# A change to a kernel

A Trainium2 kernel in raw Bass. Each change is traced through the code before it is run; then its result is given, and at the end why.

## The inputs

From the reference program:

~~~python
D_MODEL = 1024
BATCH = 1
SEQ = 256
DEPTH = 2
PLE_DIM = 256
N_MIXERS = 2
N_EVEN = (DEPTH + 1) // 2
N_ODD = DEPTH // 2
DH = 64
N_HEADS = D_MODEL // (2 * DH)
QK_WIDTH = N_HEADS * 2 * DH
V_WIDTH = N_HEADS * 2 * DH
QKV_WIDTH = 2 * QK_WIDTH + V_WIDTH
ATTN_SCALE = 1.0 / math.sqrt(DH)
ROPE_THETA = 10000.0
Q_BLOCK = 128
POOL_WINDOWS = (2, 4, 8, 16)
N_GROUPS = len(POOL_WINDOWS)
GROUP_W = D_MODEL // N_GROUPS
D_FF = 2816
N_EXPERTS = 8
TOP_K = 2
D_FF_EXPERT = 3584
RMS_EPS = 1e-6
kernel_name = "hybrid_diffattn_pool_moe_ple"
_drawn_inputs = setup_inputs
def setup_inputs(seed: int = 0) -> dict:
    key = jax.random.key(seed)
    ks = iter(jax.random.split(key, 40))
    f32 = jnp.float32
    def w(shape, fan_in):
        return jax.random.normal(next(ks), shape, f32) * (fan_in ** -0.5)
    def gain(shape):
        return 1.0 + 0.02 * jax.random.normal(next(ks), shape, f32)
    return {
        "x": jax.random.normal(next(ks), (BATCH, SEQ, D_MODEL), f32),
        "p": jax.random.normal(next(ks), (DEPTH, BATCH, SEQ, PLE_DIM), f32),
        "norm_mix": gain((DEPTH, D_MODEL)),
        "norm_ffn": gain((DEPTH, D_MODEL)),
        "norm_ple": gain((DEPTH, D_MODEL)),
        "attn_w_qkv": w((N_EVEN, D_MODEL, QKV_WIDTH), D_MODEL),
        "attn_w_o": w((N_EVEN, V_WIDTH, D_MODEL), V_WIDTH),
        "attn_q_norm": gain((N_EVEN, DH)),
        "attn_k_norm": gain((N_EVEN, DH)),
        "attn_lambda_q1": 0.1 * jax.random.normal(next(ks), (N_EVEN, DH), f32),
        "attn_lambda_k1": 0.1 * jax.random.normal(next(ks), (N_EVEN, DH), f32),
        "attn_lambda_q2": 0.1 * jax.random.normal(next(ks), (N_EVEN, DH), f32),
        "attn_lambda_k2": 0.1 * jax.random.normal(next(ks), (N_EVEN, DH), f32),
        "attn_subln": gain((N_EVEN, 2 * DH)),
        "pool_w": w((N_ODD, N_GROUPS, GROUP_W, GROUP_W), GROUP_W),
        "pool_b": 0.02 * jax.random.normal(next(ks), (N_ODD, N_GROUPS, GROUP_W), f32),
        "pool_scale": 1.0 + 0.1 * jax.random.normal(next(ks), (N_ODD, D_MODEL), f32),
        "ffn_w_gate": w((N_EVEN, D_MODEL, D_FF), D_MODEL),
        "ffn_w_up": w((N_EVEN, D_MODEL, D_FF), D_MODEL),
        "ffn_w_down": w((N_EVEN, D_FF, D_MODEL), D_FF),
        "moe_router": w((N_ODD, D_MODEL, N_EXPERTS), D_MODEL),
        "moe_w_gate": w((N_ODD, N_EXPERTS, D_MODEL, D_FF_EXPERT), D_MODEL),
        "moe_w_up": w((N_ODD, N_EXPERTS, D_MODEL, D_FF_EXPERT), D_MODEL),
        "moe_w_down": w((N_ODD, N_EXPERTS, D_FF_EXPERT, D_MODEL), D_FF_EXPERT),
        "ple_w_proj": w((DEPTH, PLE_DIM, D_MODEL), PLE_DIM),
        "ple_w_gate": w((DEPTH, D_MODEL, D_MODEL), D_MODEL),
    }
def setup_inputs(seed=0):
    import zlib
    import numpy as np
    out = dict(_drawn_inputs(seed))
    spreads = {}
    factors = {'norm_ple': 200.0,
     'attn_q_norm': 2.793,
     'attn_lambda_q1': 2.957,
     'attn_lambda_k1': 6.682,
     'attn_subln': 3.013,
     'pool_b': 19.354,
     'norm_ffn': 3.566,
     'attn_lambda_k2': 3.128,
     'pool_scale': 3.483}
    for name, (base, spread) in spreads.items():
        noise = np.random.default_rng([zlib.crc32(name.encode()), seed]).standard_normal(out[name].shape)
        drawn = base * np.exp(spread * noise) if base else spread * noise
        out[name] = __import__('jax').numpy.asarray(drawn.astype(out[name].dtype))
    for name, factor in factors.items():
        out[name] = (out[name] * factor).astype(out[name].dtype)
    return out
~~~

## The kernel

This version passes the check below. Parts that the changes do not touch are left out, as marked.

~~~python
from contextlib import ExitStack
import concourse.bass as bass
from concourse import mybir
F32 = mybir.dt.float32
BF16 = mybir.dt.bfloat16
F32R = mybir.dt.float32r
I32 = mybir.dt.int32
U32 = mybir.dt.uint32
ALU = mybir.AluOpType
ACT = mybir.ActivationFunctionType
AX_X = mybir.AxisListType.X
P = 128
SEQ = 256
TT = SEQ // P
D = 1024
KD = D // P
DH = 64
HEADS = D // (2 * DH)
SUB = 2 * HEADS
NE = 8
FF = 2816
FE = 3584
PLE = 256
EPS = 1e-6
LAM_INIT = 0.2
SCALE = DH ** -0.5
MASKED = -1e30
UNIT = 2048
RAW = 7
SPLIT = 3
AHEAD = 2
U_QKV = 0
U_WO = 12
SHARED = range(2, 16)
U_FFN = 16
JF = FF // 256
U_PLE0 = U_FFN + 3 * JF
U_POOL = U_PLE0 + 5
U_MOE = U_POOL + 1
FB = FE // 512
PER_EXPERT = 6 * FB
U_TURN = U_MOE + PER_EXPERT - 2
EXTRA = 3
U_WIDE = U_TURN - RAW - EXTRA
SLOTS = P
def trunk(nc, dram):
    ctx = ExitStack()
    with ctx:
        def sb(name, shape, dt=F32):
            return ctx.enter_context(nc.sbuf_tensor(name, shape, dt))
        def sem(name):
            return ctx.enter_context(nc.semaphore(name))
# ... lines 53 to 55 left out
        resid = sb("resid", [P, TT, D])
        xs = sb("xs", [P, TT, D])
# ... lines 58 to 72 left out
        before = sb("before", [P, P], BF16)
# ... lines 74 to 83 left out
        mean_sq = sb("mean_sq", [P, 96])
        rstd = sb("rstd", [P, 96])
# ... lines 86 to 104 left out
        ps = ctx.enter_context(nc.psum_tensor("ps", [P, 8, 512], F32))
# ... lines 106 to 122 left out
        hidden = tmp[:, 0:512]
        silu = tmp[:, 512:1024]
        sig = [tmp[:, 1024:1536], tmp[:, 1536:2048]]
        landed = [sem(f"landed{i}") for i in range(RAW)]
        extra_landed = [sem(f"extra_landed{i}") for i in range(EXTRA)]
        (hi_ready, lo_ready, shared_ready, unit_used,
         x_landed, p_landed, gain_landed0, gain_landed1, small_landed, scale_landed, bias_landed, consts_ready,
         dve_chain, pool_chain, tile0_used, counts_inverted, bands_ready, mixer_scaled,
         p_transposed, p_hi_ready, p_lo_ready,
         squares_ready, mean_ready, rstd_ready, xs_ready, xs_transposed, xt_hi_ready, xt_lo_ready,
         resid_ready, block_copied,
         rope_g_ready, qk_squares, qk_mean, qk_rstd, qk_normed, qk_half, qk_rotated, qk_transposed, qk_t_copied,
         lam_summed, lam_exp, lam_ready,
# ... lines 136 to 139 left out
         pooled, pool_hi, pool_lo,
         router_hi_ready, router_lo_ready, routed, logits_t_ready, logits_ready, gap_ready, gap_exp, mask_ready, counted, more_ready,
         rows_hi, rows_lo, rows_lo0,
         pick_ready, gathered, xe_hi_ready, xe_lo_ready, pick_transposed, pick_t_copied,
         y_hi_ready, y_lo_ready, scattered, added, stored) = (sem(n) for n in """
         hi_ready lo_ready shared_ready unit_used
         x_landed p_landed gain_landed0 gain_landed1 small_landed scale_landed bias_landed consts_ready
         dve_chain pool_chain tile0_used counts_inverted bands_ready mixer_scaled
         p_transposed p_hi_ready p_lo_ready
         squares_ready mean_ready rstd_ready xs_ready xs_transposed xt_hi_ready xt_lo_ready
         resid_ready block_copied
         rope_g_ready qk_squares qk_mean qk_rstd qk_normed qk_half qk_rotated qk_transposed qk_t_copied
         lam_summed lam_exp lam_ready
# ... lines 153 to 156 left out
         pooled pool_hi pool_lo
         router_hi_ready router_lo_ready routed logits_t_ready logits_ready gap_ready gap_exp mask_ready counted more_ready
         rows_hi rows_lo rows_lo0
         pick_ready gathered xe_hi_ready xe_lo_ready pick_transposed pick_t_copied
         y_hi_ready y_lo_ready scattered added stored""".split())
        gain_landed = [gain_landed0, gain_landed1]
        def in_wide(u):
            return U_WIDE <= u < U_WIDE + EXTRA
        def ring(u):
            return u if u < U_WIDE else u - EXTRA
        def raw_slot(u):
            if in_wide(u):
                at = (2 * D, 4 * D, 0)[u - U_WIDE]
                return wide[:, at:at + UNIT]
            return raw[:, ring(u) % RAW, :]
        def load_wait(eng, u, k=0):
            if in_wide(u):
                eng.wait_ge(extra_landed[u - U_WIDE], 16)
            else:
                eng.wait_ge(landed[ring(u) % RAW], 16 * (ring(u) // RAW + 1) + 16 * (PER_EXPERT // RAW) * k)
        def split_hi(u, k=0):
            load_wait(nc.scalar, u, k)
            if u == U_POOL:
                nc.scalar.wait_ge(mixer_scaled, 2)
            if u >= SPLIT:
                nc.scalar.wait_ge(unit_used, u - SPLIT + 1 + PER_EXPERT * k)
            nc.scalar.activation(w_hi[:, u % SPLIT, :], raw_slot(u), ACT.Copy).then_inc(hi_ready, 1)
        def split_lo(u, k=0):
            nc.vector.wait_ge(hi_ready, u + 1 + PER_EXPERT * k)
            n = UNIT // 2 if u in SHARED else UNIT
            nc.vector.tensor_tensor(w_lo[:, u % SPLIT, 0:n], raw_slot(u)[:, 0:n], w_hi[:, u % SPLIT, 0:n].bitcast(F32),
                                    ALU.subtract).then_inc(lo_ready, 1)
        def share_lo(u):
            nc.gpsimd.wait_ge(hi_ready, u + 1)
            n = UNIT // 2
            nc.gpsimd.tensor_tensor(w_lo[:, u % SPLIT, n:], raw_slot(u)[:, n:], w_hi[:, u % SPLIT, n:].bitcast(F32),
                                    ALU.subtract).then_inc(shared_ready, 1)
        def split_wait(eng, u, k=0):
            eng.wait_ge(lo_ready, u + 1 + PER_EXPERT * k)
            if u in SHARED:
                eng.wait_ge(shared_ready, u - SHARED[0] + 1)
        def load(eng, u, view, k=0):
            dst = raw_slot(u).rearrange("p (c n) -> p c n", c=view.shape[1])
            if in_wide(u):
                eng.dma_start(dst, view).then_inc(extra_landed[u - U_WIDE], 16)
                return
            if u >= RAW:
                before_it = ring(u) - RAW
                split_wait(eng, before_it if before_it < U_WIDE else before_it + EXTRA, k)
            eng.dma_start(dst, view).then_inc(landed[ring(u) % RAW], 16)
        def product(out, x, w, first, last):
            nc.tensor.matmul(out, x[0], w[0], start=first, stop=False)
            nc.tensor.matmul(out, x[0], w[1], start=False, stop=False)
            return nc.tensor.matmul(out, x[1], w[0], start=False, stop=last)
        def weights(u, c, n0, n, width):
            at = c * width + n0
            return w_hi[:, u % SPLIT, at:at + n], w_lo[:, u % SPLIT, at:at + n]
        def acts(c, tt):
            at = c * SEQ + tt * P
            return a_hi[:, at:at + P], a_lo[:, at:at + P]
        block = ctx.enter_context(nc.Block())
        @block.sync
        def _(sp):
            def chunks(w, c0, c, n0, n):
                return w.rearrange("(c p) n -> p c n", p=P)[:, c0:c0 + c, n0:n0 + n]
            sp.dma_start(resid[:, :, :], dram["x"][0].rearrange("(t p) d -> p t d", p=P)).then_inc(x_landed, 16)
            sp.dma_start(gain_bc[0], dram["norm_mix"][0].partition_broadcast(P)).then_inc(gain_landed0, 16)
            u = U_QKV
            for nb in range(6):
                for half in range(2):
                    load(sp, u, chunks(dram["attn_w_qkv"][0], 4 * half, 4, 512 * nb, 512))
                    u += 1
            def load_gain(n):
                if n >= 3:
                    sp.wait_ge(xs_ready, 4 * (n - 1))
                name = ("norm_mix", "norm_ffn", "norm_ple")[n % 3]
                sp.dma_start(gain_bc[n % 2], dram[name][n // 3].partition_broadcast(P)).then_inc(gain_landed[n % 2], 16)
            for nb in range(2):
                for half in range(2):
# ... lines 236 to 238 left out
            for j in range(JF):
                if j == 2:
                    sp.wait_ge(o_transposed, 4)
                    load_gain(1)
                    load_gain(2)
                    sp.dma_start(scale_bc, dram["pool_scale"][0].partition_broadcast(P)).then_inc(scale_landed, 16)
                    sp.dma_start(bias_row, dram["pool_b"][0].rearrange("g e -> (g e)").unsqueeze(0)).then_inc(bias_landed, 16)
                if j == 5:
                    load_gain(3)
# ... lines 248 to 255 left out
            def load_ple(layer, u, k=0):
                load(sp, u, chunks(dram["ple_w_proj"][layer], 0, 2, 0, D), k)
                for n in range(4):
                    load(sp, u + 1 + n, chunks(dram["ple_w_gate"][layer], 4 * (n % 2), 4, 512 * (n // 2), 512), k)
# ... lines 260 to 262 left out
            def expert_rows(w, e, c0, c, n0, n):
                m = w.rearrange("e (c p) n -> e p c n", p=P)[bass.ds(e, 1), :, c0:c0 + c, n0:n0 + n]
                return m.rearrange("a p c n -> (a p) c n")
            def expert_units(e, e_before, u, first=False):
                units = []
                for f in range(FB):
                    views = [expert_rows(w, e, 4 * half, 4, 512 * f, 512) for w in (ge, ue) for half in range(2)]
                    if f or not first:
                        views += [expert_rows(de, e if f else e_before, 4 * ((f - 1) % FB) + 2 * half, 2, 0, D)
                                  for half in range(2)]
                    units += [(u + n, view) for n, view in enumerate(views)]
                    u += len(views)
                return units
            def load_expert(e, e_before, k):
                for u, view in expert_units(e, e_before, U_TURN):
                    load(sp, u, view, k)
# ... lines 279 to 306 left out
            for n in range(4):
                half, tt = n // 2, n % 2
                sp.wait_ge(resid_ready, 4 * 4 + n + 1)
                cols = slice(512 * half, 512 * half + 512)
                sp.dma_start(out[:, tt, cols], resid[:, tt, cols]).then_inc(stored, 16)
            sp.wait_ge(stored, 64)
        def dense_group(j):
            return U_FFN if j == 0 else U_FFN - 1 + 3 * j
        def dense_down(j):
            return U_PLE0 - 1 if j == JF - 1 else dense_group(j + 1) + 2
        def turn_unit(t0, f):
            return U_TURN + PER_EXPERT * (t0 - 1) + 6 * f + (2 if t0 == 0 and f == 0 else 0)
        XT_OF = {0: 0, 1: 1, 2: 2, 4: 3, 5: 4}
        NORM_BANKS = {n: (3, 4, 5, 6) if n == 5 else (4, 5, 6, 7) for n in XT_OF}
        PROJ_BANKS = ((0, 1, 2, 3), (0, 1, 2, 7))
        GATE_BANKS = ((4, 5, 6, 7), (3, 4, 5, 6))
        MEANS_AT = (3, 4, 7, 8)
        ROTATE_AT = (4, 5, 8, 9)
        WO_BANKS = ((1, 4), (2, 5))
        BUFS = 3
        RESID_TILE = {1: (3, 4), 2: (2, 4), 3: (3, 4), 4: (2, 4)}
        xs_flat = xs[:, :, :].rearrange("p t n -> p (t n)")
        def quarter(a, tt, b):
            return a[:, :].rearrange("p (c s) -> p c s", c=KD)[:, 4 * b:4 * b + 4, tt * P:(tt + 1) * P]
        def bank4(bank):
            return ps[:, bank, :].rearrange("p (c s) -> p c s", c=4)
        def pool_half(y, a, g):
            return (y if g < 2 else a)[:, 512 * (g % 2):512 * (g % 2) + 512]
        HEAD_TILES = TT * HEADS
        def keys_of(i):
            return P * (i // HEADS + 1)
        @block.tensor
        def _(pe):
            def unit(u, k=0):
                split_wait(pe, u, k)
            def transpose_norm(n):
                k = XT_OF[n]
                for q in range(4):
                    tt, b = q // 2, q % 2
                    pe.wait_ge(xs_ready, 4 * n + q + 1)
                    for c in range(4):
                        last = nc.tensor.transpose(ps[:, NORM_BANKS[n][q], c * P:(c + 1) * P],
                                                   xs[:, tt, (4 * b + c) * P:(4 * b + c + 1) * P], ident[:, :])
                    last.then_inc(xs_transposed, 1)
            def tile512(u, half, bank, tt):
                for c in range(4):
                    last = product(ps[:, bank, :], acts(4 * half + c, tt), weights(u, c, 0, 512, 512),
                                   half == 0 and c == 0, half == 1 and c == 3)
                return last
            def block512(u, half, banks, k=0, norm=None, early=False):
                unit(u, k)
                for tt in range(TT):
                    if norm is not None:
                        pe.wait_ge(xt_lo_ready, 4 * XT_OF[norm] + 2 * tt + half + 1)
                    last = tile512(u, half, banks[tt], tt)
                    if early and tt == 0:
                        last.then_inc(tile0_used, 1)
                last.then_inc(unit_used, 1)
            def project(layer, tt, u):
                for half in range(2):
                    for c in range(2):
                        at = c * SEQ + tt * P
                        last = product(ps[:, PROJ_BANKS[layer][2 * tt + half], :],
                                       (p_t_hi[:, layer, at:at + P], p_t_lo[:, layer, at:at + P]),
                                       weights(u, c, 512 * half, 512, D), c == 0, c == 1)
                return last
            def gates(layer, u, k=0):
                for n in range(4):
                    half = n // 2
                    block512(u + n, n % 2, GATE_BANKS[layer][2 * half:2 * half + 2], k,
                             norm=3 * layer + 2 if n < 2 else None, early=n == 3)
            def transpose_qk(s):
                pe.wait_ge(qk_rotated, 2 * (s + 1))
                pe.wait_ge(block_copied, 8)
                for pair in range(4):
                    if s == 1:
                        pe.wait_ge(qk_t_copied, pair + 1)
                    for h in (2 * pair, 2 * pair + 1):
                        for tt in range(TT):
                            at = (h % 2) * SEQ + tt * P
                            last = nc.tensor.transpose(ps[:, 4 + pair, at:at + P],
                                                       qkv[:, tt, s * D + h * P:s * D + (h + 1) * P], ident[:, :])
                    last.then_inc(qk_transposed, 1)
            pe.wait_ge(consts_ready, 1)
            transpose_norm(0)
            for nb in range(6):
# ... lines 393 to 400 left out
                if nb == 1:
                    pe.wait_ge(xt_lo_ready, 4)
                    pe.wait_ge(p_landed, 32)
                    for layer in range(2):
                        for c in range(2):
# ... lines 406 to 412 left out
            def score(i, c):
                qt, h, nk = i // HEADS, i % HEADS, keys_of(i)
                at, rows = 256 * c, slice(DH * c, DH * c + DH)
                nc.tensor.matmul(ps[:, i % BUFS, at:at + nk], q_t[rows, h, qt * P:(qt + 1) * P],
                                 qkv[rows, 0:qt + 1, h * P:(h + 1) * P], start=True, stop=False)
                return nc.tensor.matmul(ps[:, i % BUFS, at + nk - P:at + nk], ident[:, :], causal[:, :],
                                        start=False, stop=True)
# ... lines 420 to 475 left out
            def transpose_hidden(g, k=0):
                pe.wait_ge(hidden_ready, g + 1 + FB * k)
                if g:
                    pe.wait_ge(ht_lo_ready, g + FB * k)
                for n in range(4):
                    src = (n % 2) * 256 + (n // 2) * P if g < JF else n * P
                    last = nc.tensor.transpose(ps[:, 2, n * P:(n + 1) * P], hidden[:, src:src + P], ident[:, :])
                last.then_inc(hidden_transposed, 1)
# ... lines 484 to 578 left out
            def gather(t0, k=0):
                pe.wait_ge(pick_ready, t0 + 1 + k)
                if t0 >= 2:
                    pe.wait_ge(added, 4 * (t0 - 1 + k))
                for c in range(KD):
                    for tt in range(TT):
                        last = nc.tensor.matmul(ps[:, 5 + c // 4, (c % 4) * P:(c % 4 + 1) * P],
                                                xs[:, tt, c * P:(c + 1) * P],
                                                pick[:, tt * SLOTS:(tt + 1) * SLOTS], start=tt == 0, stop=tt == TT - 1)
                    if c % 4 == 3:
                        last.then_inc(gathered, 1)
            def scatter(q, t, k=0):
                pe.wait_ge(y_lo_ready, t + 1 + k)
                pe.wait_ge(pick_t_copied, t + 1 + k)
                if q < 2:
                    pe.wait_ge(xe_lo_ready, 2 * (t + 2 + k))
                else:
                    pe.wait_ge(added, 4 * (t + k) + q - 1)
                tt, half = q // 2, q % 2
                for y, stop in ((y_hi, False), (y_lo, True)):
                    last = nc.tensor.matmul(ps[:, 5 + q % 2, :], pick_t[:, tt * P:(tt + 1) * P],
                                            y[:, 512 * half:512 * half + 512], start=not stop, stop=stop)
                last.then_inc(scattered, 1)
            def down(u, f, half, g, k=0):
                unit(u, k)
                pe.wait_ge(ht_lo_ready, g + 1 + FB * k)
                for n in range(2):
                    for c in range(2):
                        at = (2 * half + c) * P
                        last = product(ps[:, 3 + n, :], (h_t_hi[:, at:at + P], h_t_lo[:, at:at + P]),
                                       weights(u, c, 512 * n, 512, D), f == 0 and half == 0 and c == 0,
                                       f == FB - 1 and half == 1 and c == 1)
                last.then_inc(unit_used, 1)
# ... lines 612 to 658 left out
            unit(U_TURN + 2, turns)
            pe.wait_ge(pick_t_copied, turns + 1)
            project(1, 0, U_TURN + 2)
            for q in range(4):
                scatter(q, 0, turns)
            project(1, 1, U_TURN + 2).then_inc(unit_used, 1)
            transpose_norm(5)
            gates(1, U_TURN + 3, turns)
        @block.scalar
        def _(act):
            def used(u, k=0):
                act.wait_ge(unit_used, u + 1 + PER_EXPERT * k)
            def square_norm(n, tiles=range(TT)):
                for tt in tiles:
                    if 1 <= n <= 4:
                        act.wait_ge(resid_ready, 4 * (n - 1) + RESID_TILE[n][tt])
                    nc.scalar.activation(xs[:, tt, :], resid[:, tt, :], ACT.Square,
                                         accum_out=mean_sq[:, tt:tt + 1]).then_inc(squares_ready, 1)
            def transposed_hi(n):
                for q in range(4):
                    tt, b = q // 2, q % 2
                    act.wait_ge(xs_transposed, 4 * XT_OF[n] + q + 1)
                    nc.scalar.activation(quarter(a_hi, tt, b), bank4(NORM_BANKS[n][q]), ACT.Copy).then_inc(xt_hi_ready, 1)
            def sigmoids(layer, n, u, k=0):
                for tt in range(TT):
                    q = 2 * n + tt
                    if n == 1 and tt == 0:
                        act.wait_ge(tile0_used, 3 if layer == 0 else 5)
                    else:
                        used(u, k)
                    if q >= 2:
                        act.wait_ge(resid_ready, 8 * (layer + 1) + q - 1)
                    if layer == 0 and q == 0:
                        act.wait_ge(bands_ready, 1)
                    nc.scalar.activation(sig[tt], ps[:, GATE_BANKS[layer][q], :], ACT.Sigmoid).then_inc(sig_ready, 1)
            act.wait_ge(x_landed, 16)
            square_norm(0)
            split_hi(0)
            transposed_hi(0)
            split_hi(1)
            for u in range(U_QKV, U_WO):
                if u not in (4, 8):
# ... lines 701 to 708 left out
                if nb == 2:
                    act.wait_ge(small_landed, 144)
                    nc.scalar.activation(router_hi[:, 0:KD * NE], router[:, :], ACT.Copy).then_inc(router_hi_ready, 1)
                    act.wait_ge(lam_summed, 1)
                    nc.scalar.activation(lam_sum[:, :], lam_sum[:, :], ACT.Exp).then_inc(lam_exp, 1)
                if nb in (1, 3):
                    for m in (nb - 1, nb):
                        s, tt = m // 2, m % 2
                        act.wait_ge(block_copied, 4 * (s + 1))
                        if m:
                            act.wait_ge(qk_mean, m)
                        nc.scalar.activation(squares, qkv[:, tt, s * D:(s + 1) * D], ACT.Square).then_inc(qk_squares, 1)
                        if m % 2 == 0:
                            split_hi(u + 1 + AHEAD)
# ... lines 723 to 737 left out
            for i in range(HEAD_TILES + 9):
# ... lines 739 to 745 left out
                if i < HEAD_TILES:
# ... lines 747 to 752 left out
                    for c in range(2):
                        nc.scalar.activation(probs[:, b, 256 * c:256 * c + nk], ps[:, b, 256 * c:256 * c + nk], ACT.Exp,
                                             bias=smax[:, b, 2 + c:3 + c], scale=SCALE,
                                             accum_out=esum[:, b, c:c + 1]).then_inc(exp_ready, 1)
                if i >= 7 and (i - 7) % 4 == 0 and i < HEAD_TILES + 4:
                    m = (i - 7) // 4
# ... lines 759 to 761 left out
                if i >= 7 and (i - 7) % 4 < 2 and i < HEAD_TILES + 5:
                    m, part = (i - 7) // 4, (i - 7) % 4
                    for h in (2 * part, 2 * part + 1):
                        nc.scalar.activation(y_hi[:, h * P:(h + 1) * P], ps[:, 6 + m % 2, h * P:(h + 1) * P], ACT.Square,
                                             accum_out=mean_sq[:, 80 + 4 * m + h:81 + 4 * m + h]).then_inc(o_squares, 1)
                if i >= 12 and (i - 12) % 4 == 0:
                    m = (i - 12) // 4
                    act.wait_ge(o_transposed, m + 1)
                    nc.scalar.activation(quarter(a_hi, m // 2, m % 2), bank4(3), ACT.Copy,
                                         scale=sub_gain[:, 0:1]).then_inc(o_hi_ready, 1)
                if i == HEAD_TILES + 1:
                    split_hi(U_WO + AHEAD)
            for u in range(U_WO + 1, U_FFN):
                split_hi(u + AHEAD)
            def silus(g, u, k=0):
                used(u, k)
                if g:
                    act.wait_ge(hidden_ready, g + FB * k)
                nc.scalar.activation(silu, ps[:, 0, :], ACT.Silu).then_inc(silu_ready, 1)
            def hidden_hi(g, k=0):
                act.wait_ge(hidden_transposed, g + 1 + FB * k)
                nc.scalar.activation(h_t_hi[:, :], ps[:, 2, :], ACT.Copy).then_inc(ht_hi_ready, 1)
# ... lines 784 to 806 left out
            for g in range(4):
                act.wait_ge(pooled, g + 1 if g < 2 else 4)
                nc.scalar.activation(pool_half(y_hi, a_hi, g), ps[:, 4 + g, :], ACT.Copy).then_inc(pool_hi, 1)
            split_hi(U_POOL + AHEAD)
# ... lines 811 to 817 left out
            def tokens_hi(t, k=0):
                for b in range(2):
                    act.wait_ge(gathered, 2 * (t + k) + b + 1)
                    nc.scalar.activation(xe_hi[:, 512 * b:512 * b + 512], ps[:, 5 + b, :],
                                         ACT.Copy).then_inc(xe_hi_ready, 1)
            def result_hi(u, k=0):
                used(u, k)
                nc.scalar.activation(y_hi[:, :].rearrange("p (b n) -> p b n", b=2), ps[:, 3:5, :],
                                     ACT.Copy).then_inc(y_hi_ready, 1)
# ... lines 827 to 848 left out
            with act.Fori(1, turns + 1) as it:
                turn(1, it - 1)
            split_hi(U_TURN + AHEAD, turns)
            split_hi(U_TURN + 1 + AHEAD, turns)
            result_hi(U_TURN + 1, turns)
            split_hi(U_TURN + 2 + AHEAD, turns)
            for tt in range(TT):
                act.wait_ge(added, 4 * turns + 2 * tt + 2)
                square_norm(5, (tt,))
            transposed_hi(5)
            for n in range(2):
                if n == 0:
                    split_hi(U_TURN + 3 + AHEAD, turns)
                    split_hi(U_TURN + 4 + AHEAD, turns)
                sigmoids(1, n, U_TURN + 4 + 2 * n, turns)
        @block.vector
        def _(dve):
            chain = [0]
            def then(ins):
                chain[0] += 1
                ins.then_inc(dve_chain, 1)
                dve.wait_ge(dve_chain, chain[0])
            def used(u, k=0):
                dve.wait_ge(unit_used, u + 1 + PER_EXPERT * k)
            def norm_rows(n):
                for tt in range(TT):
                    dve.wait_ge(squares_ready, 2 * n + tt + 1)
                    mean_of(tt, 1, D).then_inc(mean_ready, 1)
                dve.wait_ge(gain_landed[n % 2], 16 * (n // 2 + 1))
                for q in range(4):
                    tt, b = q // 2, q % 2
                    if b == 0:
                        dve.wait_ge(rstd_ready, 2 * n + tt + 1)
                    cols = slice(512 * b, 512 * b + 512)
                    nc.vector.scalar_tensor_tensor(out=xs[:, tt, cols], in0=resid[:, tt, cols], scalar=rstd[:, tt:tt + 1],
                                                   in1=gain_bc[n % 2][:, cols], op0=ALU.mult,
                                                   op1=ALU.mult).then_inc(xs_ready, 1)
            def transposed_lo(n):
                for q in range(4):
                    tt, b = q // 2, q % 2
                    dve.wait_ge(xt_hi_ready, 4 * XT_OF[n] + q + 1)
                    nc.vector.tensor_tensor(quarter(a_lo, tt, b), bank4(NORM_BANKS[n][q]),
                                            quarter(a_hi, tt, b).bitcast(F32), ALU.subtract).then_inc(xt_lo_ready, 1)
            def mean_of(at, n, width):
                return nc.vector.tensor_scalar(mean_sq[:, at:at + n], mean_sq[:, at:at + n], 1.0 / width, EPS,
                                               ALU.mult, ALU.add)
            dve.wait_ge(x_landed, 16)
            norm_rows(0)
            split_lo(0)
            transposed_lo(0)
            split_lo(1)
            def small_inputs():
                dve.wait_ge(small_landed, 144)
                nc.vector.tensor_tensor(lam_prod[:, 0, :], lam_in[:, 0, :], lam_in[:, 1, :], ALU.mult)
                then(nc.vector.tensor_tensor(lam_prod[:, 1, :], lam_in[:, 2, :], lam_in[:, 3, :], ALU.mult))
                nc.vector.tensor_reduce(lam_sum[:, :], lam_prod[:, :, :], AX_X, ALU.add).then_inc(lam_summed, 1)
                for s in range(2):
                    for n, (angle, half) in enumerate(((0, 0), (1, 1), (0, 1), (1, 0))):
                        gain = qk_gain[:, s, half * 32:half * 32 + 32].unsqueeze(1).to_broadcast([P, TT, 32])
                        last = nc.vector.tensor_tensor(rope_g[:, s, :, n, :], rope[:, :, angle, :], gain, ALU.mult)
                last.then_inc(rope_g_ready, 1)
                dve.wait_ge(consts_ready, 1)
                nc.vector.reciprocal(inv_count[:, :], inv_count[:, :]).then_inc(counts_inverted, 1)
                nc.vector.tensor_scalar(sub_gain[:, :], sub_gain[:, :], 1.0 - LAM_INIT, None, ALU.mult)
            def embeddings_lo():
                for layer in range(2):
                    dve.wait_ge(p_hi_ready, layer + 1)
                    nc.vector.tensor_tensor(p_t_lo[:, layer, :], ps[:, 6 + layer, :], p_t_hi[:, layer, :].bitcast(F32),
                                            ALU.subtract).then_inc(p_lo_ready, 1)
            def router_and_lambda():
                dve.wait_ge(router_hi_ready, 1)
                nc.vector.tensor_tensor(router_lo[:, 0:KD * NE], router[:, :], router_hi[:, 0:KD * NE].bitcast(F32),
                                        ALU.subtract).then_inc(router_lo_ready, 1)
                dve.wait_ge(lam_exp, 1)
                then(nc.vector.tensor_tensor(neg_lam[:, :], lam_sum[:, 1:2], lam_sum[:, 0:1], ALU.subtract))
                then(nc.vector.tensor_scalar(neg_lam[:, :], neg_lam[:, :], LAM_INIT, None, ALU.subtract))
            def qk_mean_squares(m):
                at = 16 + SUB * m
                dve.wait_ge(qk_squares, m + 1)
                then(nc.vector.tensor_reduce(mean_sq[:, at:at + SUB], squares.rearrange("p (g d) -> p g d", g=SUB),
                                             AX_X, ALU.add))
                mean_of(at, SUB, DH).then_inc(qk_mean, 1)
            def rotate(m):
                s, tt = m // 2, m % 2
                x = qkv[:, tt, s * D:(s + 1) * D].rearrange("p (g d) -> p g d", g=SUB)
                x1, x2 = x[:, :, 0:32], x[:, :, 32:64]
                def factor(n):
                    return rope_g[:, s, tt, n, :].unsqueeze(1).to_broadcast([P, SUB, 32])
# ... lines 937 to 947 left out
                nc.vector.tensor_tensor(x1, x1, t, ALU.subtract)
                nc.vector.tensor_tensor(x2, x2, t2, ALU.add).then_inc(qk_rotated, 1)
            for u in range(U_QKV, U_WO):
                split_lo(u + AHEAD)
# ... lines 952 to 961 left out
            def softmax_end(j):
                b, nk = j % BUFS, keys_of(j)
                dve.wait_ge(exp_ready, 2 * (j + 1))
                then(nc.vector.reciprocal(esum[:, b, 2:4], esum[:, b, 0:2]))
                then(nc.vector.tensor_tensor(esum[:, b, 3:4], esum[:, b, 3:4], neg_lam[:, :], ALU.mult))
                second = probs[:, b, 256:256 + nk]
                then(nc.vector.tensor_scalar(second, second, esum[:, b, 3:4], None, ALU.mult))
                nc.vector.scalar_tensor_tensor(out=probs[:, b, 0:nk], in0=probs[:, b, 0:nk], scalar=esum[:, b, 2:3],
                                               in1=second, op0=ALU.mult, op1=ALU.add).then_inc(probs_ready, 1)
            for i in range(HEAD_TILES + 9):
                if i < HEAD_TILES:
# ... lines 973 to 981 left out
                if i >= 9 and (i - 9) % 4 == 0 and (i - 9) // 4 < 4:
                    m = (i - 9) // 4
                    dve.wait_ge(o_squares, 4 * (m + 1))
                    mean_of(80 + 4 * m, 4, 2 * DH).then_inc(o_mean, 1)
                if i >= 10 and (i - 10) % 4 == 0 and (i - 10) // 4 < 4:
                    m = (i - 10) // 4
# ... lines 988 to 990 left out
                    scale = rstd[:, 80 + 4 * m:84 + 4 * m].unsqueeze(2).to_broadcast([P, 4, 2 * DH])
                    nc.vector.tensor_tensor(o, o, scale, ALU.mult).then_inc(o_normed, 1)
                if i >= 12 and (i - 12) % 4 == 0:
                    m = (i - 12) // 4
# ... lines 995 to 1011 left out
            def hiddens(g, u, k=0):
                used(u, k)
                dve.wait_ge(silu_ready, g + 1 + FB * k)
                if g:
                    dve.wait_ge(hidden_transposed, g + FB * k)
                nc.vector.tensor_tensor(hidden, silu, ps[:, 1, :], ALU.mult).then_inc(hidden_ready, 1)
            def hidden_lo(g, k=0):
                dve.wait_ge(ht_hi_ready, g + 1 + FB * k)
                nc.vector.tensor_tensor(h_t_lo[:, :], ps[:, 2, :], h_t_hi[:, :].bitcast(F32),
                                        ALU.subtract).then_inc(ht_lo_ready, 1)
# ... lines 1022 to 1040 left out
            def add_gated(layer, n):
                for tt in range(TT):
                    q = 2 * n + tt
                    dve.wait_ge(sig_ready, 4 * layer + q + 1)
                    nc.vector.tensor_tensor(sig[tt], sig[tt], ps[:, PROJ_BANKS[layer][2 * tt + n], :],
                                            ALU.mult).then_inc(projected, 1)
                    dve.wait_ge(projected, 4 * layer + q + 1)
                    r = resid[:, tt, 512 * n:512 * n + 512]
                    nc.vector.tensor_tensor(r, r, sig[tt], ALU.add).then_inc(resid_ready, 1)
# ... lines 1050 to 1091 left out
            then(nc.vector.tensor_tensor(mask[:, 0:TT, :], chose[:, :, 0, :], chose[:, :, 1, :], ALU.add))
            nc.vector.tensor_tensor(mask[:, 2, :], mask[:, 0, :], mask[:, 1, :], ALU.add).then_inc(mask_ready, 1)
            dve.wait_ge(counted, 1)
            nc.vector.memset(place[:, :, 2 * NE:2 * NE + 1], -1.0)
# ... lines 1096 to 1103 left out
            def picks(t, k=0):
                if t:
                    dve.wait_ge(pick_transposed, t + k)
                for tt in range(TT):
                    last = nc.vector.tensor_scalar(pick[:, tt * SLOTS:(tt + 1) * SLOTS], iota_slot[:, :],
                                                   place[:, tt, bass.ds(t + k, 1)], None, ALU.is_equal)
                last.then_inc(pick_ready, 1)
            def tokens_lo(t, k=0):
                for b in range(2):
                    dve.wait_ge(xe_hi_ready, 2 * (t + k) + b + 1)
                    cols = slice(512 * b, 512 * b + 512)
                    nc.vector.tensor_tensor(xe_lo[:, cols], ps[:, 5 + b, :], xe_hi[:, cols].bitcast(F32),
                                            ALU.subtract).then_inc(xe_lo_ready, 1)
            def result_lo(t, k=0):
                dve.wait_ge(y_hi_ready, t + 1 + k)
                nc.vector.tensor_tensor(y_lo[:, :].rearrange("p (b n) -> p b n", b=2), ps[:, 3:5, :],
                                        y_hi[:, :].bitcast(F32).rearrange("p (b n) -> p b n", b=2),
                                        ALU.subtract).then_inc(y_lo_ready, 1)
            def add_result(q, t, k=0):
                tt, half = q // 2, q % 2
                dve.wait_ge(scattered, 4 * (t + k) + q + 1)
                r = resid[:, tt, 512 * half:512 * half + 512]
                nc.vector.scalar_tensor_tensor(out=r, in0=ps[:, 5 + q % 2, :], scalar=gate[:, tt, bass.ds(t + k, 1)],
                                               in1=r, op0=ALU.mult, op1=ALU.add).then_inc(added, 1)
            picks(0)
            dve.wait_ge(gap_exp, 1)
# ... lines 1130 to 1174 left out
            split_lo(U_TURN + AHEAD, turns)
            split_lo(U_TURN + 1 + AHEAD, turns)
            result_lo(0, turns)
            for q in range(4):
                add_result(q, 0, turns)
            norm_rows(5)
            split_lo(U_TURN + 2 + AHEAD, turns)
            transposed_lo(5)
            for n in range(2):
                if n == 0:
                    split_lo(U_TURN + 3 + AHEAD, turns)
                    split_lo(U_TURN + 4 + AHEAD, turns)
                add_gated(1, n)
        @block.gpsimd
        def _(pool):
            chain = [0]
            def then(ins):
                chain[0] += 1
                ins.then_inc(pool_chain, 1)
                pool.wait_ge(pool_chain, chain[0])
# ... lines 1195 to 1209 left out
            nc.gpsimd.iota(iota_expert[:, :], pattern=[[1, NE]], base=0, channel_multiplier=0,
                           allow_small_or_imprecise_dtypes=True).then_inc(consts_ready, 1)
            pool.wait_ge(consts_ready, 1)
            def root(at, n):
                return nc.gpsimd.tensor_tensor(rstd[:, at:at + n], mean_sq[:, at:at + n], minus_half[:, 0:n], ALU.pow)
            def norm_root(n):
                for tt in range(TT):
                    pool.wait_ge(mean_ready, 2 * n + tt + 1)
                    root(tt, 1).then_inc(rstd_ready, 1)
            pool.dma_start(rope[:, :, :, :], dram["rope"].rearrange("(t p) a n -> p t a n", p=P)).then_inc(small_landed, 16)
            for n, name in enumerate(("attn_q_norm", "attn_k_norm")):
                pool.dma_start(qk_gain[:, n, :], dram[name][0].partition_broadcast(P)).then_inc(small_landed, 16)
            for n, name in enumerate(("attn_lambda_q1", "attn_lambda_k1", "attn_lambda_q2", "attn_lambda_k2")):
                pool.dma_start(lam_in[:, n, :], dram[name][0].partition_broadcast(P)).then_inc(small_landed, 16)
            pool.dma_start(router[:, :].rearrange("p (c e) -> p c e", c=KD),
                           dram["moe_router"][0].rearrange("(c p) e -> p c e", p=P)).then_inc(small_landed, 16)
            pool.dma_start(sub_gain[:, :], dram["attn_subln"].rearrange("a p -> p a"),
                           allow_slow_non_contiguous=True).then_inc(small_landed, 16)
            norm_root(0)
            for layer in range(2):
                pool.dma_start(p_sb[:, layer], dram["p"][layer, 0].rearrange("(t p) n -> p t n", p=P)).then_inc(p_landed, 16)
            nc.gpsimd.memset(router_hi[:, KD * NE:].bitcast(F32), 0.0)
            nc.gpsimd.memset(router_lo[:, KD * NE:].bitcast(F32), 0.0)
            def rotate_half(m):
                s, tt = m // 2, m % 2
                pool.wait_ge(qk_normed, m + 1)
                if m == 0:
                    pool.wait_ge(rope_g_ready, 1)
                else:
                    pool.wait_ge(qk_rotated, m)
                x1 = qkv[:, tt, s * D:(s + 1) * D].rearrange("p (g d) -> p g d", g=SUB)[:, :, 0:32]
                nc.gpsimd.tensor_tensor(turned[1].rearrange("p (g d) -> p g d", g=SUB), x1,
                                        rope_g[:, s, tt, 3, :].unsqueeze(1).to_broadcast([P, SUB, 32]),
                                        ALU.mult).then_inc(qk_half, 1)
            for u in range(U_QKV, U_WO):
                if u + AHEAD in SHARED:
                    share_lo(u + AHEAD)
                if u in MEANS_AT:
                    m = MEANS_AT.index(u)
                    pool.wait_ge(qk_mean, m + 1)
                    root(16 + SUB * m, SUB).then_inc(qk_rstd, 1)
                if u in ROTATE_AT:
                    rotate_half(ROTATE_AT.index(u))
            for m in range(4):
                pool.wait_ge(o_mean, m + 1)
                root(80 + 4 * m, 4).then_inc(o_rstd, 1)
                if m == 2:
                    share_lo(U_WO + AHEAD)
# ... lines 1258 to 1282 left out
            nc.gpsimd.nop().then_inc(bands_ready, 1)
            pool.wait_ge(scale_landed, 16)
            pool.wait_ge(bias_landed, 16)
            nc.gpsimd.tensor_tensor(bias_row, bias_row, scale_bc[0:1, :], ALU.mult).then_inc(mixer_scaled, 1)
            load_wait(pool, U_POOL)
            w = raw_slot(U_POOL).rearrange("p (g c e) -> p g c e", g=4, c=2)
            scale = scale_bc.rearrange("p (g e) -> p g e", g=4).unsqueeze(2).to_broadcast([P, 4, 2, 256])
            nc.gpsimd.tensor_tensor(w, w, scale, ALU.mult).then_inc(mixer_scaled, 1)
            norm_root(2)
            norm_root(3)
# ... lines 1293 to 1299 left out
_INS = ["x", "p", "norm_mix", "norm_ffn", "norm_ple", "attn_w_qkv", "attn_w_o", "attn_q_norm", "attn_k_norm",
# ... lines 1301 to 1303 left out
def kernel(**inputs):
# ... lines 1305 to 1313 left out
    dram = {}
    for key, a in arrays.items():
        dram[key[3:-5]] = nc.dram_tensor(key, a.shape, mybir.dt.from_np(a.dtype), kind="ExternalInput").ap()
    dram["out"] = nc.dram_tensor("out_0_dram", (1, SEQ, D), F32, kind="ExternalOutput").ap()
# ... lines 1318 to 1321 left out
~~~

## The check

Each version is built for the chip and then run in the instruction-level simulator with its race detector on. The run must end, and the outputs must be finite and agree with the reference within bounds. A version can fail by a data race, a semaphore race, a deadlock, NaN or inf, wrong values, a read of memory that it has not written, or a refusal by the build. The simulator fills memory that was never written with NaN and refuses most reads of bytes that still belong to an earlier tile.

## Change 1, to the kernel above

~~~diff
--- before.py
+++ after.py
@@ -31,7 +31,7 @@
 AHEAD = 2
 U_QKV = 0
 U_WO = 12
-SHARED = range(2, 16)
+SHARED = (0, *range(2, 16))
 U_FFN = 16
 JF = FF // 256
 U_PLE0 = U_FFN + 3 * JF
@@ -126,7 +126,7 @@
         landed = [sem(f"landed{i}") for i in range(RAW)]
         extra_landed = [sem(f"extra_landed{i}") for i in range(EXTRA)]
         (hi_ready, lo_ready, shared_ready, unit_used,
-         x_landed, p_landed, gain_landed0, gain_landed1, small_landed, scale_landed, bias_landed, consts_ready,
+         x_landed0, x_landed1, p_landed, gain_landed0, gain_landed1, small_landed, scale_landed, bias_landed, consts_ready,
          dve_chain, pool_chain, tile0_used, counts_inverted, bands_ready, mixer_scaled,
          p_transposed, p_hi_ready, p_lo_ready,
          squares_ready, mean_ready, rstd_ready, xs_ready, xs_transposed, xt_hi_ready, xt_lo_ready,
@@ -143,7 +143,7 @@
          pick_ready, gathered, xe_hi_ready, xe_lo_ready, pick_transposed, pick_t_copied,
          y_hi_ready, y_lo_ready, scattered, added, stored) = (sem(n) for n in """
          hi_ready lo_ready shared_ready unit_used
-         x_landed p_landed gain_landed0 gain_landed1 small_landed scale_landed bias_landed consts_ready
+         x_landed0 x_landed1 p_landed gain_landed0 gain_landed1 small_landed scale_landed bias_landed consts_ready
          dve_chain pool_chain tile0_used counts_inverted bands_ready mixer_scaled
          p_transposed p_hi_ready p_lo_ready
          squares_ready mean_ready rstd_ready xs_ready xs_transposed xt_hi_ready xt_lo_ready
@@ -160,6 +160,7 @@
          pick_ready gathered xe_hi_ready xe_lo_ready pick_transposed pick_t_copied
          y_hi_ready y_lo_ready scattered added stored""".split())
         gain_landed = [gain_landed0, gain_landed1]
+        x_landed = [x_landed0, x_landed1]
         def in_wide(u):
             return U_WIDE <= u < U_WIDE + EXTRA
         def ring(u):
@@ -194,7 +195,7 @@
         def split_wait(eng, u, k=0):
             eng.wait_ge(lo_ready, u + 1 + PER_EXPERT * k)
             if u in SHARED:
-                eng.wait_ge(shared_ready, u - SHARED[0] + 1)
+                eng.wait_ge(shared_ready, SHARED.index(u) + 1)
         def load(eng, u, view, k=0):
             dst = raw_slot(u).rearrange("p (c n) -> p c n", c=view.shape[1])
             if in_wide(u):
@@ -219,7 +220,8 @@
         def _(sp):
             def chunks(w, c0, c, n0, n):
                 return w.rearrange("(c p) n -> p c n", p=P)[:, c0:c0 + c, n0:n0 + n]
-            sp.dma_start(resid[:, :, :], dram["x"][0].rearrange("(t p) d -> p t d", p=P)).then_inc(x_landed, 16)
+            for tt in range(TT):
+                sp.dma_start(resid[:, tt, :], dram["x"][0, tt * P:(tt + 1) * P, :]).then_inc(x_landed[tt], 16)
             sp.dma_start(gain_bc[0], dram["norm_mix"][0].partition_broadcast(P)).then_inc(gain_landed0, 16)
             u = U_QKV
             for nb in range(6):
@@ -324,7 +326,8 @@
         ROTATE_AT = (4, 5, 8, 9)
         WO_BANKS = ((1, 4), (2, 5))
         BUFS = 3
-        RESID_TILE = {1: (3, 4), 2: (2, 4), 3: (3, 4), 4: (2, 4)}
+        BY_TILE, BY_HALF = ((0, 0), (0, 1), (1, 0), (1, 1)), ((0, 0), (1, 0), (0, 1), (1, 1))
+        QUARTERS = {0: BY_TILE, 1: BY_HALF, 2: BY_TILE, 3: BY_HALF, 4: BY_TILE, 5: BY_TILE}
         xs_flat = xs[:, :, :].rearrange("p t n -> p (t n)")
         def quarter(a, tt, b):
             return a[:, :].rearrange("p (c s) -> p c s", c=KD)[:, 4 * b:4 * b + 4, tt * P:(tt + 1) * P]
@@ -668,12 +671,17 @@
         def _(act):
             def used(u, k=0):
                 act.wait_ge(unit_used, u + 1 + PER_EXPERT * k)
-            def square_norm(n, tiles=range(TT)):
-                for tt in tiles:
-                    if 1 <= n <= 4:
-                        act.wait_ge(resid_ready, 4 * (n - 1) + RESID_TILE[n][tt])
-                    nc.scalar.activation(xs[:, tt, :], resid[:, tt, :], ACT.Square,
-                                         accum_out=mean_sq[:, tt:tt + 1]).then_inc(squares_ready, 1)
+            def square_norm(n, k=0):
+                for q, (tt, b) in enumerate(QUARTERS[n]):
+                    if n == 0:
+                        act.wait_ge(x_landed[tt], 16)
+                    elif n < 5:
+                        act.wait_ge(resid_ready, 4 * (n - 1) + q + 1)
+                    else:
+                        act.wait_ge(added, 4 * k + q + 1)
+                    cols, at = slice(512 * b, 512 * b + 512), 2 * tt + b
+                    nc.scalar.activation(xs[:, tt, cols], resid[:, tt, cols], ACT.Square, scale=D ** -0.5,
+                                         accum_out=mean_sq[:, at:at + 1]).then_inc(squares_ready, 1)
             def transposed_hi(n):
                 for q in range(4):
                     tt, b = q // 2, q % 2
@@ -691,7 +699,6 @@
                     if layer == 0 and q == 0:
                         act.wait_ge(bands_ready, 1)
                     nc.scalar.activation(sig[tt], ps[:, GATE_BANKS[layer][q], :], ACT.Sigmoid).then_inc(sig_ready, 1)
-            act.wait_ge(x_landed, 16)
             square_norm(0)
             split_hi(0)
             transposed_hi(0)
@@ -852,9 +859,7 @@
             split_hi(U_TURN + 1 + AHEAD, turns)
             result_hi(U_TURN + 1, turns)
             split_hi(U_TURN + 2 + AHEAD, turns)
-            for tt in range(TT):
-                act.wait_ge(added, 4 * turns + 2 * tt + 2)
-                square_norm(5, (tt,))
+            square_norm(5, turns)
             transposed_hi(5)
             for n in range(2):
                 if n == 0:
@@ -871,18 +876,23 @@
             def used(u, k=0):
                 dve.wait_ge(unit_used, u + 1 + PER_EXPERT * k)
             def norm_rows(n):
-                for tt in range(TT):
-                    dve.wait_ge(squares_ready, 2 * n + tt + 1)
-                    mean_of(tt, 1, D).then_inc(mean_ready, 1)
+                def mean(tt):
+                    dve.wait_ge(squares_ready, 4 * n + QUARTERS[n].index((tt, 1)) + 1)
+                    nc.vector.tensor_scalar(mean_sq[:, 8 + tt:9 + tt], mean_sq[:, 2 * tt:2 * tt + 1],
+                                            mean_sq[:, 2 * tt + 1:2 * tt + 2], EPS, ALU.add,
+                                            ALU.add).then_inc(mean_ready, 1)
+                mean(0)
                 dve.wait_ge(gain_landed[n % 2], 16 * (n // 2 + 1))
                 for q in range(4):
                     tt, b = q // 2, q % 2
                     if b == 0:
                         dve.wait_ge(rstd_ready, 2 * n + tt + 1)
                     cols = slice(512 * b, 512 * b + 512)
-                    nc.vector.scalar_tensor_tensor(out=xs[:, tt, cols], in0=resid[:, tt, cols], scalar=rstd[:, tt:tt + 1],
+                    nc.vector.scalar_tensor_tensor(out=xs[:, tt, cols], in0=resid[:, tt, cols], scalar=rstd[:, 8 + tt:9 + tt],
                                                    in1=gain_bc[n % 2][:, cols], op0=ALU.mult,
                                                    op1=ALU.mult).then_inc(xs_ready, 1)
+                    if q == 0:
+                        mean(1)
             def transposed_lo(n):
                 for q in range(4):
                     tt, b = q // 2, q % 2
@@ -892,7 +902,6 @@
             def mean_of(at, n, width):
                 return nc.vector.tensor_scalar(mean_sq[:, at:at + n], mean_sq[:, at:at + n], 1.0 / width, EPS,
                                                ALU.mult, ALU.add)
-            dve.wait_ge(x_landed, 16)
             norm_rows(0)
             split_lo(0)
             transposed_lo(0)
@@ -1178,8 +1187,8 @@
             for q in range(4):
                 add_result(q, 0, turns)
             norm_rows(5)
+            transposed_lo(5)
             split_lo(U_TURN + 2 + AHEAD, turns)
-            transposed_lo(5)
             for n in range(2):
                 if n == 0:
                     split_lo(U_TURN + 3 + AHEAD, turns)
@@ -1215,17 +1224,18 @@
             def norm_root(n):
                 for tt in range(TT):
                     pool.wait_ge(mean_ready, 2 * n + tt + 1)
-                    root(tt, 1).then_inc(rstd_ready, 1)
+                    root(8 + tt, 1).then_inc(rstd_ready, 1)
             pool.dma_start(rope[:, :, :, :], dram["rope"].rearrange("(t p) a n -> p t a n", p=P)).then_inc(small_landed, 16)
             for n, name in enumerate(("attn_q_norm", "attn_k_norm")):
                 pool.dma_start(qk_gain[:, n, :], dram[name][0].partition_broadcast(P)).then_inc(small_landed, 16)
+            norm_root(0)
             for n, name in enumerate(("attn_lambda_q1", "attn_lambda_k1", "attn_lambda_q2", "attn_lambda_k2")):
                 pool.dma_start(lam_in[:, n, :], dram[name][0].partition_broadcast(P)).then_inc(small_landed, 16)
+            share_lo(0)
             pool.dma_start(router[:, :].rearrange("p (c e) -> p c e", c=KD),
                            dram["moe_router"][0].rearrange("(c p) e -> p c e", p=P)).then_inc(small_landed, 16)
             pool.dma_start(sub_gain[:, :], dram["attn_subln"].rearrange("a p -> p a"),
                            allow_slow_non_contiguous=True).then_inc(small_landed, 16)
-            norm_root(0)
             for layer in range(2):
                 pool.dma_start(p_sb[:, layer], dram["p"][layer, 0].rearrange("(t p) n -> p t n", p=P)).then_inc(p_landed, 16)
             nc.gpsimd.memset(router_hi[:, KD * NE:].bitcast(F32), 0.0)
~~~

### Trace

1. The hunks in order:
 - `SHARED` gains unit 0 and becomes a tuple.
 - `x_landed` splits into two semaphores, in both name lists, plus a list over them.
 - `split_wait` uses `SHARED.index(u) + 1`.
 - The x load becomes two DMAs, one per tile of `resid`.
 - `RESID_TILE` is replaced by `QUARTERS`.
 - `square_norm` does four half-row squares with scale `D ** -0.5`, into `mean_sq` columns 0..3.
 - Both `x_landed` waits, on ACT and DVE, are removed; norm 5 is called with `turns`.
 - `norm_rows` adds the two partial means into columns 8 and 9, reads `rstd` 8 and 9, and issues `mean(1)` after q = 0.
 - `transposed_lo(5)` moves ahead of `split_lo(U_TURN + 2 + AHEAD)`.
 - `norm_root` uses 8 + tt; on Pool, `norm_root(0)` moves up and `share_lo(0)` is added.

2. Unit 0 is now shared. `split_lo(0)` writes `w_lo[:, 0, 0:1024]`, and `share_lo(0)` writes 1024:2048 after `hi_ready` >= 1. The halves are disjoint. `split_hi(0)` has waited for the load, so `hi_ready` carries the landing of raw slot 0 to Pool.
 PE's `unit(0)` waits `lo_ready` >= 1 and `shared_ready` >= 1. The SP reload of raw slot 0 for unit 7 calls `split_wait` on unit 0, so it waits for Pool's read too. Slot 0 of `w_lo` is written again for unit 3, after `split_hi(3)` waits `unit_used` >= 1.

3. Does the shared count still match program order? Pool increments for unit 0, then 2, 3 and on to 15. The tuple index gives unit 0 -> 1, unit 2 -> 2, unit 15 -> 15. Unit 1 is not in the tuple, and its `split_lo` writes the full 2048. In the Pool loop u = 0 gives `share_lo(2)`, which is the second increment. The counts agree.

4. Could Pool's new order block? Pool issues three small DMAs, waits `mean_ready` 1 and 2, issues four lambda DMAs, then waits `hi_ready` >= 1.
 `mean_ready` needs DVE's `mean(0)`, which needs ACT's squares 1 and 2, which need `x_landed[0]`. DVE then needs the gain (SP DMA) and `rstd_ready` 1 before q = 0, then `mean(1)`, which needs squares 4. Pool then does its second root. ACT goes on to `split_hi(0)` after its four squares, with no wait on Pool.
 The later Pool DMAs (router, sub_gain, p) feed only `small_landed` 144 and `p_landed` 32. PE waits for p at nb == 1, while `share_lo(0)` depends on nothing from PE. The small DMAs still number 1 + 2 + 4 + 1 + 1 = 9, that is 144. No cycle.

5. Who guards `resid` now that DVE has no x wait? ACT waits `x_landed[tt]` for each quarter. `QUARTERS[0]` is by tile, so squares 1 and 2 prove tile 0 and squares 3 and 4 prove tile 1. DVE q = 0,1 come after `rstd_ready` 1, hence after `mean(0)` and squares >= 2. DVE q = 2,3 come after `rstd_ready` 2, hence after squares >= 4. The order is transitive. Each DMA has its own semaphore, so full counts of 16 are exact, as the Trainium skill on DMA demands.

6. Square counts for the half order, norm 1: the order is (0,0), (1,0), (0,1), (1,1). `index((0, 1))` = 2, so `mean(0)` waits 4 + 3 = 7, covering (0,0) and (0,1). `mean(1)` waits 8. For norm 2, by tile: 8 + 2 = 10 and 8 + 4 = 12. For norm 5: 22 and 24. Six norms give 24 squares.

7. Do the quarters match the producers? The old `RESID_TILE` gave tile 0 done at 3 for norms 1 and 3, and at 2 for norms 2 and 4, which fits BY_HALF and BY_TILE.
 Norm 3 is printed: `add_gated(0, n)` runs n outer, tt inner, hence (0,0), (1,0), (0,1), (1,1), with `resid_ready` 9..12, and ACT waits 4·2 + q + 1 = 9..12. Norm 5: `add_result` has tt = q // 2, half = q % 2, and ACT waits `added` 4·turns + 1..4. The producers for norms 1, 2 and 4 are partly left out; the half order inside a tile there is not shown.

8. The arithmetic: ACT computes Square(x / 32) with an accumulator output, so each half sums x²/1024. The Trainium skill on ScalarE has scale applied ahead of the function. DVE then forms sum0 + sum1 + EPS. The old path was sum / 1024 + EPS, the same value. A `[P, 1]` scalar with an fp32 immediate is legal on VectorE, and both inputs start at partition 0.

9. Column collisions: 0..3 hold partials, 8 and 9 means; `qk` uses 16..79 and the o path 80..95. Pool's `root(8 + tt, 1)` reads and writes column 8 + tt, and DVE reads `rstd` there. Partials of norm n+1 overwrite columns 0..3 only after `resid_ready` values that DVE posts after norm n's means. No overlap appears.

10. ACT now writes squares into `xs` earlier: are the old readers finished?
 - Norms 2 and 3: `transposed_hi` of the preceding transposed norm has waited for every `xs_transposed` on ACT itself.
 - Norm 1: ACT has also waited `o_transposed` up to 4 by i = 24.
 - Norm 4: the `pool_hi` loop waits `pooled` 4 before it, so pooling's reads are over.
 - Norm 5: gather reads `xs`. The first add of the last scatter implies `scatter(0, 0, turns)`, which waits `xe_lo_ready` 2·(turns + 2), and that follows `gathered` of pass turns + 1. Closed.
 The printed code defines `xs_flat` but its uses are left out, so an alias cannot be traced there.

11. Squares of one quarter run while DVE writes other quarters of `resid`: the column ranges are disjoint. DVE overwrites the squares in `xs` only after both halves of that tile are counted. PE transposing tile 0 of `xs` does not touch tile 1, where ACT may still be writing.

12. The moved `transposed_lo(5)`: it needs `xt_hi_ready`, from `transposed_hi(5)`, from PE's `transpose_norm(5)`. Before that PE needs unit U_TURN + 2, split by `split_lo(U_TURN + AHEAD, turns)`, which stays earlier. ACT's `split_hi(U_TURN + 4)` waits only for units up to U_TURN + 1 to be used. `gates` begins with U_TURN + 3, also split earlier; U_TURN + 4 follows once DVE finishes. No cycle.
 Banks: the first gate write, bank 3, waits `xt_lo_ready` 17, when q = 0 has been read out of bank 3. Bank 4 waits 19, after q = 1 was read. Unchanged counts.

13. Removed waits: `RESID_TILE` had one printed reader, which is rewritten. The new last wait of each of norms 1 to 5 equals the old last one, so ACT waits for nothing there that it did not already await at the same place.

14. Forecast: nothing printed fails. The riskiest new access is ACT's early Square into `xs` at the first finished quarter of `resid`; for norm 5 it is closed by `pe.wait_ge(xe_lo_ready, 2 * (t + 2 + k))`, and for norm 4 by the `pooled` waits. The remaining doubt is the half order of producers and uses of `xs_flat` in omitted lines. A pass is the expected result.

Verdict before the run: it passes the check (chance of passing: 84 in 100).

### Result

The version passed the check.

## Why change 1 passed

A near version failed with a semaphore race:

~~~text
SemaphoreRace: Activation (I-5145) waits for semaphore $114 x_landed >= 16, which can be met by SP (I-52) (incremented it to 16) and also by SP (I-53) (incremented it to 32): on hardware the wait may pass after either.
~~~

From that version to this one (the hunks that bear on the fault; 3 others are left out):

~~~diff
--- before.py
+++ after.py
@@ -127,5 +127,5 @@
         extra_landed = [sem(f"extra_landed{i}") for i in range(EXTRA)]
         (hi_ready, lo_ready, shared_ready, unit_used,
-         x_landed, p_landed, gain_landed0, gain_landed1, small_landed, scale_landed, bias_landed, consts_ready,
+         x_landed0, x_landed1, p_landed, gain_landed0, gain_landed1, small_landed, scale_landed, bias_landed, consts_ready,
          dve_chain, pool_chain, tile0_used, counts_inverted, bands_ready, mixer_scaled,
          p_transposed, p_hi_ready, p_lo_ready,
@@ -144,5 +144,5 @@
          y_hi_ready, y_lo_ready, scattered, added, stored) = (sem(n) for n in """
          hi_ready lo_ready shared_ready unit_used
-         x_landed p_landed gain_landed0 gain_landed1 small_landed scale_landed bias_landed consts_ready
+         x_landed0 x_landed1 p_landed gain_landed0 gain_landed1 small_landed scale_landed bias_landed consts_ready
          dve_chain pool_chain tile0_used counts_inverted bands_ready mixer_scaled
          p_transposed p_hi_ready p_lo_ready
@@ -161,4 +161,5 @@
          y_hi_ready y_lo_ready scattered added stored""".split())
         gain_landed = [gain_landed0, gain_landed1]
+        x_landed = [x_landed0, x_landed1]
         def in_wide(u):
             return U_WIDE <= u < U_WIDE + EXTRA
@@ -221,5 +222,5 @@
                 return w.rearrange("(c p) n -> p c n", p=P)[:, c0:c0 + c, n0:n0 + n]
             for tt in range(TT):
-                sp.dma_start(resid[:, tt, :], dram["x"][0, tt * P:(tt + 1) * P, :]).then_inc(x_landed, 16)
+                sp.dma_start(resid[:, tt, :], dram["x"][0, tt * P:(tt + 1) * P, :]).then_inc(x_landed[tt], 16)
             sp.dma_start(gain_bc[0], dram["norm_mix"][0].partition_broadcast(P)).then_inc(gain_landed0, 16)
             u = U_QKV
@@ -674,5 +675,5 @@
                 for q, (tt, b) in enumerate(QUARTERS[n]):
                     if n == 0:
-                        act.wait_ge(x_landed, 16 * (tt + 1))
+                        act.wait_ge(x_landed[tt], 16)
                     elif n < 5:
                         act.wait_ge(resid_ready, 4 * (n - 1) + q + 1)
~~~

The x load is now two DMAs that are in flight together, and norm 0 starts on tile 0 before tile 1 is known to have landed. That is the easiest place to break. It holds because each DMA has its own count: `sp.dma_start(resid[:, tt, :], ...).then_inc(x_landed[tt], 16)` is met by `act.wait_ge(x_landed[tt], 16)`, and only one DMA can bring each semaphore to 16.

The near version had both DMAs increment one `x_landed`, with `act.wait_ge(x_landed, 16 * (tt + 1))`. Its message says that the Activation wait for `x_landed >= 16` can be met by SP (I-52) and also by SP (I-53). The message adds that on hardware the wait may pass after either, and the Trainium skill's page on DMA gives the reason: each DMA adds 16 in parts as its engines finish, so DMAs in flight that share a semaphore can fill a count between them. Tile 0 could then be squared before it had landed.

The original kernel was safe with one DMA on one semaphore. VectorE's removed wait is covered by order: ACT posts `squares_ready` only after `x_landed[tt]`, and `norm_rows` waits for those counts before its reads of `resid`.

The trace in hindsight. The forecast was right. Step 5 decided it: each x DMA has its own semaphore, so a count of 16 is exact, and VectorE's reads of `resid` follow through `squares_ready`.

One sentence is false. Step 9 says partials are overwritten "only after `resid_ready` values"; for norm 5 the wait is `act.wait_ge(added, 4 * k + q + 1)`. Its conclusion stands, since VectorE posts `added` after norm 4's means.

The recounted figures agree: `squares_ready` 7 and 8, 10 and 12, 22 and 24; `small_landed` 144; `xt_lo_ready` 17 and 19.

Step 7 left open the producers' order for norms 1, 2 and 4, and step 10 the uses of `xs_flat`, both on left-out lines. The clean run, with the race detector on, found no fault there.

To carry over. When one DMA is split so that a consumer can start on the first part, check that each part waited for on its own while others are in flight has its own semaphore, and that an engine whose direct wait was removed still follows the landing through another engine's count.
